# A change to a kernel

A Trainium2 kernel in raw Bass. Each change is traced through the code before it is run; then its result is given, and at the end why.

## The inputs

From the reference program:

~~~python
D_MODEL = 1024
BATCH = 1
SEQ = 256
DEPTH = 2
PLE_DIM = 256
DIFF_HEADS = 8
DIFF_HEAD_DIM = 64
DIFF_V_DIM = 2 * DIFF_HEAD_DIM
MLA_HEADS = 8
MLA_Q_RANK = 384
MLA_KV_RANK = 256
MLA_NOPE_DIM = 64
MLA_ROPE_DIM = 32
MLA_V_DIM = 64
ROPE_THETA = 10000.0
REL_BUCKETS = 32
REL_MAX_DIST = 128
DENSE_FF = 2816
N_EXPERTS = 8
TOP_K = 2
EXPERT_FF = 3584
EXPERT_BLOCK = 128
Q_BLOCK = 128
EPS = 1e-5
DEEPNORM_ALPHA = (2.0 * DEPTH) ** 0.25
DEEPNORM_BETA = (8.0 * DEPTH) ** -0.25
N_DENSE = (DEPTH + 1) // 2
N_MOE = DEPTH // 2
DIFF_Q_COLS = DIFF_HEADS * 2 * DIFF_HEAD_DIM
DIFF_K_COLS = DIFF_HEADS * 2 * DIFF_HEAD_DIM
DIFF_V_COLS = DIFF_HEADS * DIFF_V_DIM
GATE_COLS = 2 * D_MODEL
IN_SIZES = (DIFF_Q_COLS, DIFF_K_COLS, DIFF_V_COLS, MLA_Q_RANK, MLA_KV_RANK, MLA_ROPE_DIM, GATE_COLS)
IN_SPLIT_IDX = [sum(IN_SIZES[:j + 1]) for j in range(len(IN_SIZES) - 1)]
IN_COLS = sum(IN_SIZES)
GRID_W = 64
EPS_2 = 1e-6
A_HEADS = 8
A_KV_HEADS = 2
A_HEAD_DIM = 64
A_BLOCK = 128
def setup_inputs(seed=0):
    out = dict(first_inputs(seed))
    for name, value in second_inputs(seed + 1).items():
        if name != "x":
            out[name + "_2"] = value
    return out
def setup_inputs(seed=0):
    import zlib
    import numpy as np
    out = dict(_drawn_inputs(seed))
    spreads = {}
    factors = {'b_gate': 4.847,
     'diff_subln_g': 3.43,
     'mla_q_norm_g': 4.995,
     'mla_kv_norm_g': 7.088,
     'q_norm_g_2': 8.0,
     'k_norm_g_2': 8.0}
    for name, (base, spread) in spreads.items():
        noise = np.random.default_rng([zlib.crc32(name.encode()), seed]).standard_normal(out[name].shape)
        drawn = base * np.exp(spread * noise) if base else spread * noise
        out[name] = jnp.asarray(drawn.astype(out[name].dtype))
    for name, factor in factors.items():
        out[name] = (out[name] * factor).astype(out[name].dtype)
    return out
~~~

## The kernel

This version passes the check below. Parts that the changes do not touch are left out, as marked.

~~~python
import math
from contextlib import ExitStack
from dataclasses import dataclass
import concourse.bass as bass
from concourse import mybir
from concourse.alu_op_type import AluOpType as ALU
F32 = mybir.dt.float32
F32R = mybir.dt.float32r
I32 = mybir.dt.int32
I16 = mybir.dt.int16
ACT = mybir.ActivationFunctionType
AX = mybir.AxisListType
# ... lines 13 to 20 left out
JOINT = {("wo", 0, 1): "m0", ("wo", 1, 1): "m1", ("wo2", 0, 1): "f20", ("wo2", 1, 1): "f21", ("dn", 0, 1): "n1",
         ("dn", 1, 1): "out"}
# ... lines 23 to 44 left out
    def at(self, *key):
        if self.known is None:
            return None, 0
        return self.known[key]
    def counted(self):
        self.known, self.found, self.n = self.found, {}, {}
class Memory:
# ... lines 52 to 73 left out
    def first(self, t, hl, c):
# ... lines 75 to 77 left out
        with ExitStack() as c0:
# ... lines 79 to 81 left out
            with ExitStack() as c1:
# ... lines 83 to 105 left out
                self.w, self.wT = t("w", [128, 2, 384], F32, c1), t("wT", [128, 2, 384], F32, c1)
# ... lines 107 to 113 left out
        with ExitStack() as c0:
            self.y0 = t("y", [128, 2, 1024], F32, c0)
            with ExitStack() as c1:
                self.hT = hl("hT", [128, 22, 256], c1)
# ... lines 118 to 130 left out
    def moe(self, t, hl, c):
# ... lines 132 to 135 left out
        with ExitStack() as c0:
            self.gate, self.mask = t("gate", [128, 2, 8], F32, c0), t("mask", [128, 2, 8], F32, c0)
            self.pos, self.cnt = t("pos", [128, 2, 8], F32, c0), t("cnt", [1, 8], I32, c0)
            with ExitStack() as c1:
                self.lgt, self.rv = t("lgt", [128, 2, 8], F32, c1), t("rv", [128, 8], F32, c1)
                self.ky, self.oh = t("ky", [128, 2, 8], F32, c1), t("oh", [128, 2, 2, 8], F32, c1)
                self.mm, self.kx = t("mm", [128, 2, 2], F32, c1), t("kx", [128, 2], F32, c1)
                self.g12, self.tri = t("g12", [128, 3, 2], F32, c1), t("tri", [128, 2, 128], F32, c1)
            with ExitStack() as c1:
                self.fg1, self.fb1 = t("fg", [128, 1024], F32, c1), t("fb", [128, 1024], F32, c1)
            self.xs, self.iota = hl("xs", [128, 2, 1024], c0), t("iota", [128, 256], I16, c0)
            self.sel, self.selg = t("sel", [128, 2, 256], F32R, c0), t("selg", [128, 2, 256], F32, c0)
            self.selgT = t("selgT", [128, 2, 256], F32, c0)
            self.hTe, self.hb = hl("hTe", [128, 28, 256], c0), t("hb", [128, 2, 2, 512], F32, c0)
    def second(self, t, hl, c):
        with ExitStack() as c0:
            self.gm, self.odn = t("gm", [128, 4, 2, 512], F32, c0), t("odn", [128, 2, 8, 64], F32, c0)
            with ExitStack() as c1:
                self.bd = t("bd", [128, 2, 32], F32, c1)
                self.qkv = t("qkv", [128, 3, 2, 512], F32, c1)
                self.mk, self.ng = t("mk", [128, 16, 64], F32, c1), t("ng", [128, 64], F32, c1)
                with ExitStack() as c2:
                    self.grid(t, hl, c2)
                with ExitStack() as c2:
                    self.delta(t, c2)
            self.md, self.obT3 = t("md", [128, 2, 1024], F32, c0), hl("obT2", [128, 4, 256], c0)
            self.mT2 = hl("mT2", [128, 8, 256], c0)
        self.hT2 = hl("hT2", [128, 22, 256], c)
        self.cwf, self.sgf = t("cwf", [128, 44, 3], F32, c), t("sgf", [128, 4, 256], F32, c)
        self.ci = [t("ci0", [128, 4, 258], F32, c)]
        with ExitStack() as c0:
            self.gn, self.hrm = t("gn", [128, 1024], F32, c0), t("hrm", [128, 2, 1024], F32, c0)
        self.ci += [t("ci1", [128, 4, 258], F32, c)]
        self.co = [t(f"co{k}", [128, 4, 256], F32, c) for k in range(2)]
    def grid(self, t, hl, c):
        self.ob2 = t("ob2", [128, 2, 512], F32, c)
        self.sqd = t("sqd", [128, 16, 64], F32, c)
        self.sgd = self.sqd[:, :, :].rearrange("p (c k) n -> p c (k n)", c=4)
        with ExitStack() as c1:
            self.qk, self.sqa = t("qka", [128, 2, 10, 64], F32, c1), t("sqa", [128, 4, 320], F32, c1)
            self.gr, self.gg = t("gr", [128, 2, 2, 32], F32, c1), t("gga", [128, 2, 64], F32, c1)
            self.va = t("va", [128, 2, 2, 64], F32, c1)
            self.cw, self.cin = t("cw", [128, 12, 5], F32, c1), [t(f"cin{k}", [128, 4, 260], F32, c1) for k in range(2)]
            self.cv = t("cv", [128, 4, 256], F32, c1)
            self.al, self.sp = t("al", [128, 2, 16], F32, c1), t("sp", [128, 2, 16], F32, c1)
            self.kk2 = t("kk2", [128, 2, 2, 2, 64], F32, c1)
            self.qT2, self.kT2 = t("qT2", [128, 4, 256], F32, c1), t("kT2", [128, 2, 256], F32, c1)
            self.sg_, self.pT2 = t("sg_", [128, 2, 2, 512], F32, c1), t("pT2", [128, 2, 2, 512], F32, c1)
            self.mxg, self.smg = t("mxg", [128, 2, 4], F32, c1), t("smg", [128, 2, 4], F32, c1)
        self.oaT2 = hl("oaT2", [128, 4, 256], c)
    def delta(self, t, c):
        two = lambda name, shape: [t(f"{name}{d}", shape, F32, c) for d in range(2)]
        self.dsm, self.gt = t("sm4", [128, 4, 2, 16], F32, c), t("gt", [128, 2, 2, 8], F32, c)
        self.S = [[t(f"S{d}{k}", [128, 4, 64], F32, c) for k in range(2)] for d in range(2)]
# ... lines 190 to 199 stand in the diff
        self.split = None
        if form == "b":
            self.units = [(W, 0, kt, n0 + c, min(256, w - c)) for c in range(0, w, 256)]
        else:
            self.units = [(W, k, min(4, kt - k), n0, w) for k in range(0, kt, 4)]
class Plan:
    def __init__(self, a, m, lead=True):
        self.a, self.m, self.slot, self.gemms, self.order = a, m, {}, {}, []
        for i in range(2):
            self.mixer(i)
            self.ffn(i)
        for l in range(2):
            self.mixer2(l)
            self.ffn2(l)
        self.units, self.unit, self.end = [], {}, []
        held = set(JOINT.values())
        for step in self.order:
            late = step[0] in ("ln", "rms", "out") and step[1] in held
            if step[0] == "u":
                self.unit[step[1:]] = len(self.units)
                self.units.append(self.gemms[step[1]].units[step[2]])
                late = step[1] in JOINT and step[2] == len(self.gemms[step[1]].units) - 1
            self.end.append(len(self.units) + (step[0] == "soon") - late)
        self.split = {g.split for g in self.gemms.values()}
    def gemm(self, key, *args):
        self.gemms[key] = Gemm(*args)
        return [("u", key, j) for j in range(len(self.gemms[key].units))]
    def mixer(self, i):
        a, m = self.a, self.m
        W = a["w_in"][i]
        xt = [("xT", "x0", 4)] if i == 0 else [("xT", "f0", 1)]
        job = []
        for nm, n0 in (("q", 0), ("k", 1024)):
            for cb in range(2):
                job += self.gemm((nm, i, cb), "qkv", m.xT, W, "b", 8, n0 + 512 * cb, 512, xt)
        for cb in range(2):
            job += self.gemm(("v", i, cb), "qkv", m.xT, W, "a", 8, 2048 + 512 * cb, 512, xt)
        o = self.order
        far, bias = lambda *n: [("far", k) for k in n], lambda *n: [("bias", k) for k in n]
        cq = self.gemm(("cq", i), "mla", m.xT, W, "a", 8, 3072, 384, xt)
        ck = self.gemm(("ck", i), "mla", m.xT, W, "a", 8, 3456, 288, xt)
        uq = self.gemm(("uq", i, 0), "mla", m.cqT, a["w_uq"][i], "a", 3, 0, 512, [("cqT", i)])
        uq += self.gemm(("uq", i, 1), "mla", m.cqT, a["w_uq"][i], "a", 3, 512, 256, [("cqT", i)])
        ukv = self.gemm(("ukv", i, 0), "mla", m.ckT, a["w_ukv"][i], "a", 2, 0, 512, [("ckT", i)])
        ukv += self.gemm(("ukv", i, 1), "mla", m.ckT, a["w_ukv"][i], "a", 2, 512, 512, [("ckT", i)])
        if i == 1:
            self.gemms["cq", i].split = "f0"
        if i == 0:
            o += [("embed",)] + job[0:2] + [("tables",)] + job[2:4] + far(0, 1) + cq[0:1] + bias(0) + far(2) + [("angles",)] + cq[1:]
            o += bias(1) + far(3) + ck[0:1] + bias(2) + far(4) + ck[1:] + [("lnorm", i)]
            for k in range(3, 6):
# ... lines 251 to 253 left out
                o += [u] + bias(7 + k) + (far(9 + k) if k < 3 else [])
            o += bias(11) + [("rope", i)] + job[4:6] + [("qTm", i)]
            rest = job[6:]
        else:
            o += cq + ck + [("lnorm", i)] + job[0:2] + [("cT", i)] + job[2:3] + uq + ukv
            o += [("rope", i)] + job[3:5] + [("qTm", i)]
            rest = job[5:]
        o += [("ms", i, 0)]
        for hp in range(4):
            if hp < 3:
                o += [("ms", i, hp + 1)]
            if hp == 3:
                o += [("ds", i, 0)]
            n = len(rest) > 4 - hp
            o += rest[0:1] + [("mt", i, hp)] + rest[1:1 + n] + [("mp", i, hp)]
            del rest[0:1 + n]
        o += rest
        o += [("dstart", i)]
        job = []
        for cb in (2, 3, 0, 1):
            job += self.gemm(("g", i, cb), "gate", m.xT, W, "a", 8, 3744 + 512 * cb, 512, xt)
        for cb in range(2):
            job += self.gemm(("bo", i, cb), "gate", m.obT, a["w_branch_mla"][i], "a", 4, 512 * cb, 512, [("obT", i)])
        o += [("ds", i, 1), ("dw", i, 0)] + job[0:1]
        for h in range(8):
            if h < 7:
                o += [("dw", i, h + 1)]
            o += [("soon",)]
            if h:
                o += [("dp", i, h - 1)]
            o += [("dt", i, h)]
            if h < 6:
                o += [("ds", i, h + 2)]
            if h == 6:
                o += [("gates", i, 1)]
            if h < 7:
                o += job[h + 1:h + 2]
        o += [("dp", i, 7), ("dnorm", i)] + job[8:] + [("gates", i, 0)]
        o += [("oaT", i, 0), ("oaT", i, 4)]
        for cb in range(2):
            o += self.gemm(("bd", i, cb), "merge", m.oaT, a["w_branch_diff"][i], "a", 8, 512 * cb, 512,
                           [("oaT", i, 0), ("oaT", i, 4)])
        o += [("mT", i, 0), ("mT", i, 1)]
        for cb in range(2):
            o += self.gemm(("wo", i, cb), "merge", m.mT, a["w_out"][i], "a", 8, 512 * cb, 512,
                           [("mT", i, 0), ("mT", i, 1)])
        o += [("ln", f"m{i}")]
    def ffn(self, i):
        a, m, o = self.a, self.m, self.order
        xt = [("xT", f"m{i}", 1)]
        if i == 0:
            for cb in range(6):
# ... lines 306 to 312 stand in the diff
        for cb in range(2):
            o += self.gemm(("pg", i, cb), "ple", m.xT, a["w_ple_gate"][i], "a", 8, 512 * cb, 512, xt)
            o += self.gemm(("pp", i, cb), "ple", m.pTe if i == 0 else m.pTe1, a["w_ple_proj"][i], "a", 2, 512 * cb, 512,
                           [("pT", i)])
        if i == 1:
            self.moe(xt)
        o += [("ln", f"f{i}")]
    def moe(self, xt):
        a, m, o = self.a, self.m, self.order
        o += self.gemm(("rt",), "route", m.xT, a["router_w"][0], "a", 8, 0, 8, xt)
        o += [("route",), ("select", 0), ("gather", 0)]
        for ex in range(8):
            W1, W3, W2 = a["expert_w1"][0, ex], a["expert_w3"][0, ex], a["expert_w2"][0, ex]
            xg = [("xg", ex, half, d0) for half in range(2) for d0 in (0, 4)]
            o += [("gains",)] if ex == 7 else []
            o += [("begin", ex), ("turn", ex)]
            for cb in range(7):
                o += self.gemm(("e1", ex, cb), "moe", m.xT, W1, "m", 8, 512 * cb, 512, xg)
                if cb > 0:
                    o += [("across", ex, cb - 1)]
                o += self.gemm(("e3", ex, cb), "moe", m.xT, W3, "m", 8, 512 * cb, 512, xg)
                if cb == 5 and ex < 7:
                    o += [("select", ex + 1)]
            if ex < 7:
                o += [("gather", ex + 1)]
            o += [("across", ex, 6)]
            for cb in range(2):
                o += self.gemm(("e2", ex, cb), "moe", m.hTe, W2, "m", 28, 512 * cb, 512,
                               [("hTe", ex, c) for c in range(7)])
                if cb == 1:
                    o += [("scatter", ex, 0)]
            o += [("scatter", ex, 1), ("finish", ex)]
    def mixer2(self, l):
        a, m, o = self.a, self.m, self.order
        W = a["w_in_2"][l]
        o += [("rms", f"n{l}")]
        xt = [("xT", f"n{l}", 1)]
        din = []
        for j in range(3):
            din.append(self.gemm(("dc", l, j), "conv", m.xT, W, "b", 8, 768 + 512 * j, 512, xt))
        z = self.gemm(("z", l), "conv", m.xT, W, "a", 8, 2336, 512, xt)
        bd = self.gemm(("bd2", l), "conv", m.xT, W, "a", 8, 2304, 32, xt)
        job = []
        for col in range(4):
            job += self.gemm(("gm", l, col), "gate", m.xT, W, "a", 8, 2848 + 512 * col, 512, xt)
        o += [("cstart", l)]
        o += self.gemm(("qa", l), "grid", m.xT, W, "a", 8, 0, 512, xt)
        self.gemms["qa", l].split = f"n{l}"
        o += self.gemm(("ka", l), "grid", m.xT, W, "a", 8, 512, 256, xt)
# ... lines 362 to 377 stand in the diff
        o += [("mdT", l, 0), ("mdT", l, 1)]
        for cb in range(2):
            o += self.gemm(("wo2", l, cb), "merge2", m.mT2, a["w_out_2"][l], "a", 8, 512 * cb, 512,
                           [("mdT", l, 0), ("mdT", l, 1)])
    def delta(self, l, fill):
        o = self.order
        o += [("dd", l)]
        for t in range(2):
            o += [("kq", l, t), ("de", l, t, 0), ("de", l, t, 1), ("gram", l, t)]
        o += fill[0:1]
        for t in range(2):
            o += [("qkT", l, t, 0), ("qkT", l, t, 1)]
        o += fill[1:2]
        for step in range(2):
            K = [(l, step, d) for d in range(2)]
            o += [("t0",) + k for k in K]
            for k in range(1, 6):
                o += [("lq", k) + c for c in K]
                if step == 1 and k < 3:
                    o += [("s1", l, 0, d, k - 1) for d in range(2)]
                o += [("lu", k) + c for c in K]
                if step == 1 and k < 3:
                    o += [("s2", l, 0, d, k - 1) for d in range(2)]
            o += [("du",) + k for k in K]
        for n in range(2):
            o += [("s1", l, 1, d, n) for d in range(2)] + [("s2", l, 1, d, n) for d in range(2)]
        o += [("dend", l)] + fill[2:]
    def ffn2(self, l):
        a, m, o = self.a, self.m, self.order
        o += [("rms", f"f2{l}"), ("fstart", l)]
        xt = [("xT", f"f2{l}", 1)]
        for cb in range(6):
# ... lines 410 to 418 stand in the diff
    def __init__(self, k, e):
        self.e, self.p, self.m, self.a, self.c = e, k.plan, k.m, k.a, k.counts
        self.at = k.counts.at
        self.prev, self.next_unit, self.tiles = None, 0, 2
    def up(self, name, *keys):
        sem, by = self.c.up(name, *keys)
        self.prev = (sem, self.c.n[name])
        return sem, by
    def psum(self, *key):
        return self.m.ps[self.p.slot[key]]
    def run(self):
        order, j = self.p.order, 0
        while j < len(order):
            if order[j][0] == "begin":
                n = j
                while order[n][0] != "finish":
                    n += 1
                self.expert(order[j][1], j + 1, n)
                j = n
            else:
                self.step(j)
            j += 1
    def step(self, j):
        self.j = j
        self.ahead(min(self.p.end[j] + AHEAD, len(self.p.units)))
        self.do(self.p.order[j])
    def more(self):
        self.ahead(min(self.p.end[self.j] + 1 + AHEAD, len(self.p.units)))
    def ahead(self, n):
        while self.next_unit < n:
            self.weights(self.next_unit)
            self.next_unit += 1
    def weights(self, u):
        pass
    def expert(self, ex, j0, j1):
        state = self.state()
        n = dict(self.c.n)
        with self.e.If(self.count[ex] > 128):
            self.tiles = 2
            for j in range(j0, j1):
                self.step(j)
        self.restore(state)
        self.c.n = n
        with self.e.Else():
            self.tiles = 1
            for j in range(j0, j1):
                self.step(j)
    def state(self):
        return self.prev, self.next_unit
    def restore(self, state):
        self.prev, self.next_unit = state
class Tensor(Engine):
# ... lines 471 to 488 left out
    def do(self, step):
# ... lines 490 to 511 left out
        elif what == "qTm":
            self.e.wait_ge(*self.at("rope", a[0]))
            q4 = self.m.qr[:, :, :].rearrange("p t (h n) -> p t h n", h=8)
            for nm, src in (("q", q4), ("k", self.m.kk)):
                for h0 in (0, 4):
                    self.heads("mla", src, ("hT" + nm, a[0], h0), h0, 4, 96)
# ... lines 518 to 554 left out
        elif what == "ctr":
            self.conv_turn(*a)
        elif what == "gT":
            self.e.wait_ge(*self.at("grope", a[0], 1))
            self.grid_turn(a[0])
        elif what == "gs":
            self.grid_scores(*a)
        elif what == "gt":
            self.turn_scores("grid", self.m.sg_, ("gt",) + a, ("gexp",) + a, a[1] % 2, 4)
        elif what == "gp":
            self.grid_values(*a)
        elif what == "obT2":
            self.e.wait_ge(*self.at("ob2", a[0], 3))
            self.turned("grid", self.m.ob2, ("obT2",) + a, 0, 4)
        elif what in ("dd", "de", "kq", "gram", "qkT", "t0", "lq", "lu", "du", "s1", "s2"):
            self.delta(what, *a)
# ... lines 571 to 580 left out
    def joint(self, g):
# ... lines 582 to 585 left out
        for t in range(2):
            c = slice(t * 128, t * 128 + 128)
            for j in (n - 2, n - 1):
                u = self.p.unit[g, j]
                _, k0, kc, n0, w = self.p.units[u]
                if t == 0:
                    for need in G.needs[j:j + 1] if len(G.needs) == n else G.needs:
                        self.e.wait_ge(*self.at(*need))
# ... lines 594 to 602 left out
    def unit(self, g, j):
# ... lines 604 to 618 left out
        elif j == 0:
            for need in G.needs:
                self.e.wait_ge(*self.at(*need))
# ... lines 622 to 755 left out
    def diff_values(self, i, h):
# ... lines 757 to 761 left out
        e.wait_ge(*self.at("dwT", i, h))
        e.matmul(ps[:, 640:768], m.wT[:, b, 0:128], v(0), start=True, stop=False)
        e.matmul(ps[:, 640:768], m.wT[:, b, 128:256], v(1), start=False, stop=True)
        ins = e.matmul(ps[:, 512:640], m.wT[:, b, 256:384], v(0), start=True, stop=True)
# ... lines 766 to 820 left out
    def conv_turn(self, l, j):
        e, m = self.e, self.m
        key = ("ctr", l, j)
# ... lines 824 to 845 left out
    def grid_scores(self, l, hp):
# ... lines 847 to 849 left out
        ps = self.fill(("gs", l, hp), ("gs", l, hp))
# ... lines 851 to 855 left out
        ins.then_inc(*self.up("mm_grid", ("full", "gs", l, hp)))
    def grid_values(self, l, hp):
        e, m, b = self.e, self.m, hp % 2
        ps = self.fill(("gp", l, hp), ("ob2", l, hp))
        e.wait_ge(*self.at("gt", l, hp))
# ... lines 861 to 867 left out
        ins.then_inc(*self.up("mm_grid", ("full", "gp", l, hp)))
    def delta(self, what, *a):
        if what in ("dd", "de", "kq", "gram", "qkT"):
            self.delta_front(what, *a)
        elif what == "s1" or what == "s2":
            self.delta_scan(what, *a)
        else:
            self.delta_inverse(what, *a)
    def delta_front(self, what, l, t=0, d=0):
        e, m = self.e, self.m
        key = (what, l, t, d) if what in ("de", "qkT") else (what, l, t) if what != "dd" else (what, l)
# ... lines 879 to 932 left out
    def delta_inverse(self, what, *a):
# ... lines 934 to 954 left out
        else:
# ... lines 956 to 960 left out
            ps = self.fill(key, ("qdT",) + K)
# ... lines 962 to 973 left out
    def delta_scan(self, what, l, step, d, n):
# ... lines 975 to 977 left out
        S = m.S[d][(2 * step + n) % 2]
        before = (l, step, d, 0) if n else (l, 0, d, 1)
        half = lambda h: slice(64 * (h % 2), 64 * (h % 2) + 64)
        if what == "s1":
            if first:
                return
            if n == 0:
                e.wait_ge(*self.at("qdT", *K))
            e.wait_ge(*self.at("S", *before))
            self.on_state(("s1",) + K4, ("vn",) + K4, m.dwT[d], S, r)
            return
        if n == 0:
            e.wait_ge(*self.at("kd", *K))
        e.wait_ge(*(self.at("u", *K) if first else self.at("vn", *K4)))
        ps = self.fill(("s2",) + K4, ("od",) + K4)
        for h in range(8):
            ins = e.matmul(ps[half(h), h // 2 * 64:h // 2 * 64 + 64], m.kd[d][r, h * 64:h * 64 + 64],
                           m.u[d][r, h * 64:h * 64 + 64], start=True, stop=True)
        ins.then_inc(*self.up("mm_delta", ("full", "s2") + K4))
        for h in range(8):
            ins = e.matmul(ps[r, 512 + h * 64:512 + h * 64 + 64], m.qkT[t][d][r, h * 64:h * 64 + 64],
                           m.u[d][r, h * 64:h * 64 + 64], start=True, stop=True)
        ins.then_inc(*self.up("mm_delta", ("full", "o") + K4))
        if not first:
            self.on_state(("sq",) + K4, ("oq",) + K4, m.qdT[d], S, r)
# ... lines 1003 to 1012 left out
class Scalar(Engine):
# ... lines 1014 to 1024 left out
    def root(self, key):
        n = {"cq": (0, 2), "ck": (2, 4), "ln": (0, 1), "rms": (12, 13), "dn": (0, 16), "gn8": (0, 8), "gn2": (0, 2),
# ... lines 1027 to 1031 left out
    def do(self, step):
# ... lines 1033 to 1056 left out
        elif what == "qTm":
            for nm, dst in (("q", m.qTm), ("k", m.kTm)):
                for h0 in (0, 4):
                    self.heads("mla", ("hT" + nm, a[0], h0), dst, h0, 4, 96)
# ... lines 1061 to 1073 left out
        elif what == "dt":
            e.wait_ge(*self.at("full", "dt", *a))
            e.activation(m.wT[:, a[1] % 2, :], self.psum("dv", *a)[:, 0:384], ACT.Copy) \
                .then_inc(*self.up("a_diff", ("dwT",) + a))
# ... lines 1078 to 1083 left out
        elif what == "gates":
            c = slice(2 * a[1], 2 * a[1] + 2)
            e.wait_ge(*self.at("ev", "g", a[0], 2 * a[1] + 1))
            e.activation(m.g[:, c], m.g[:, c], ACT.Sigmoid).then_inc(*self.up("a_gate", ("gate",) + a))
        elif what == "dnorm":
            self.root(("dn", a[0]))
# ... lines 1090 to 1122 left out
        elif what == "silu":
            e.wait_ge(*self.at("tap", *a))
            e.activation(m.sgd, m.cv[:, :, :], ACT.Sigmoid).then_inc(*self.up("a_conv", ("tsg",) + a))
        elif what == "ctr":
            e.wait_ge(*self.at("full", "ctr", *a))
            e.activation(m.qkv[:, a[1]], bands(self.psum("ctr", *a)), ACT.Copy).then_inc(*self.up("a_conv", ("ctr",) + a))
        elif what == "gn":
            self.root((("gn8", "gn2")[a[2]],) + a[0:2])
        elif what == "gT":
# ... lines 1132 to 1135 left out
        elif what == "gs":
            self.soft("grid", m.sg_, m.mxg, m.smg, a[1] % 2, ((0, 0, 256), (1, 256, 256)), ("gmx",) + a, ("gexp",) + a)
        elif what == "gt":
            e.wait_ge(*self.at("full", "gt", *a))
            e.activation(m.pT2[:, a[1] % 2, :, :], bands(self.psum("gt", *a)), ACT.Copy) \
                .then_inc(*self.up("a_grid", ("gt",) + a))
        elif what == "obT2":
            self.high("grid", ("obT2",) + a, bands(self.psum("obT2", *a), 4), m.oaT2[0][:, :, :])
        elif what == "qknorm":
            self.root(("qk0", a[0]))
            self.root(("qk1", a[0]))
        elif what in ("dd", "de", "kq", "qkT", "t0", "lq", "du"):
            self.delta(what, *a)
# ... lines 1149 to 1154 left out
        elif what == "fend":
            self.convolved(a[0], 5, 1)
    def product(self, g, G):
        e, m, nm = self.e, self.m, g[0]
        if nm in ("bo", "bd", "wo", "w2", "w3", "pp", "e3", "oat", "od", "wo2", "dn"):
            if nm == "w3":
                cb, n = g[1], G.w // 128
                e.wait_ge(*self.at("ev", "w3", cb))
                e.activation(m.hT[0][:, 4 * cb:4 * cb + n, :],
                             m.tmp[:, 0:2 * G.w].rearrange("p (k n) -> p k n", n=256), ACT.Copy) \
                    .then_inc(*self.up("hi_ffn", ("hiT", "hT", cb)))
# ... lines 1166 to 1211 left out
        elif nm == "dc":
            if g[2] == 2:
                e.wait_ge(*self.at("tap", g[1], 0))
            e.activation(m.cin[g[2] % 2][:, :, 2:258], bands(ps, 4), ACT.Copy).then_inc(*self.up("a_conv", ("ev",) + g))
        elif nm == "z":
            e.activation(m.zs[:, :, :], bands(ps), ACT.Sigmoid).then_inc(*self.up("a_conv", ("zsg", g[1])))
# ... lines 1218 to 1237 left out
    def convolved(self, l, cb, k):
# ... lines 1239 to 1243 left out
        else:
            e.wait_ge(*self.at("fm", l, cb))
            e.activation(m.hT2[0][:, 4 * cb:4 * cb + n, :], m.co[1][:, 0:n, :], ACT.Copy) \
                .then_inc(*self.up("hi_ffn2", ("hiT", "hT2", l, cb)))
# ... lines 1248 to 1284 left out
    def rms(self, tag):
        l = int(tag[-1])
        g = ("dn", l - 1) if tag[0] == "n" else ("wo2", l)
# ... lines 1288 to 1309 left out
    def delta(self, what, *a):
        e, m = self.e, self.m
        d = a[-1]
        if what == "dd":
            ps = self.psum("dd", *a)
            e.wait_ge(*self.at("sm0", *a))
            e.activation(m.dsm[:, 1], m.dsm[:, 0], ACT.Exp)
            e.activation(m.dsm[:, 2], m.dsm[:, 2], ACT.Exp)
            for a_ in range(2):
                hp = slice(64 * a_, 64 * a_ + 64)
                for c in range(2):
                    src = ps[hp, 512 * c + 64:512 * c + 96].rearrange("p (t r a) -> p t r a", t=2, a=2)[:, :, :, a_]
                    ins = e.activation(m.gt[hp, c], src, ACT.Exp)
            ins.then_inc(*self.up("a_delta", ("sme",) + a))
        elif what == "de":
            e.wait_ge(*self.at("e1", *a))
            e.activation(m.E[d], m.E[d], ACT.Exp, scale=-1.0).then_inc(*self.up("a_delta", ("e2",) + a))
        elif what == "kq":
            self.copy(("kq",) + a, ("kq",) + a, m.W[a[1]][:, :, :], 0, 1024, 2)
        elif what == "qkT":
            self.copy(("qkT",) + a, ("qkT",) + a, m.qkT[a[1]][d][:, :], 0, 512)
        elif what == "t0":
            self.copy(("t0",) + a, ("TT",) + a, m.W[d][:, 1, :], 0, 512)
        elif what == "lq":
            self.copy(("lq",) + a, ("q",) + a, m.Q[d][:, :], 0, 512)
        elif what == "du":
            self.copy(("du",) + a, ("u",) + a, m.u[d][:, :], 0, 512)
            e.wait_ge(*self.at("full", "dT", *a))
            for nm, dst, o in (("wT", m.dwT[d], 0), ("qdT", m.qdT[d], 256)):
                src = bands(self.psum("dT", *a))[:, :, o:o + 256].rearrange("p c (r n) -> p c r n", r=4)
                e.activation(dst[:, :, :].rearrange("p r (c n) -> p c r n", c=2), src, ACT.Copy) \
                    .then_inc(*self.up("a_delta", (nm,) + a))
# ... lines 1342 to 1346 left out
class Vector(Engine):
# ... lines 1348 to 1367 left out
    def do(self, step):
# ... lines 1369 to 1428 left out
                     (ALL, ALL, ALL))
        elif what == "route":
            self.route()
        elif what == "select":
            self.select(a[0])
        elif what == "gather":
            for d0 in (0, 4):
                key = ("xg", a[0], 1, d0)
                e.wait_ge(*self.at("full", *key))
                e.tensor_copy(m.xT[1][:, d0:d0 + 4, :], bands(self.psum(*key), 4)).then_inc(*self.up("d_moe", key))
        elif what == "across":
            ex, cb = a
            n = 128 * self.tiles
            self.low("moe", ("hTe", ex, cb), bands(self.psum("ac", ex, cb), 4)[:, :, 0:n], m.hTe,
                     (ALL, slice(4 * cb, 4 * cb + 4), slice(0, n)))
        elif what == "scatter":
            yy = m.y1[:, :, 512 * a[1]:512 * a[1] + 512]
            e.wait_ge(*self.prev)
            e.wait_ge(*self.at("full", "sc", *a))
            e.tensor_tensor(yy, yy, bands(self.psum("sc", *a)), ALU.add).then_inc(*self.up("d_moe", ("y",) + a))
        elif what == "rms":
            self.rms(a[0])
        elif what == "out":
            for t in range(2):
                self.add_tile(("dn", 1, 1), t)
        elif what == "cstart":
            for k in range(2):
                e.memset(m.cin[k][:, :, 0:2], 0.0)
                ins = e.memset(m.cin[k][:, :, 258:260], 0.0)
            ins.then_inc(*self.up("d_conv", ("edges", a[0])))
        elif what == "tap":
            self.tap(*a)
        elif what == "silu":
            e.wait_ge(*self.at("tsg", *a))
            e.tensor_tensor(m.cv[:, :, :], m.cv[:, :, :], m.sgd, ALU.mult).then_inc(*self.up("d_conv", ("cv",) + a))
        elif what == "gn":
            self.grid_norm(*a)
        elif what == "gr":
            self.grid_rope(*a)
        elif what == "gs":
            b = a[1] % 2
            e.wait_ge(*self.at("full", "gs", *a))
            e.tensor_scalar(m.sg_[:, b], bands(self.psum("gs", *a)), 0.125, None, ALU.mult) \
                .then_inc(*self.up("d_grid", ("gs",) + a))
            self.maxima("grid", m.sg_, m.mxg, b, ((0, 0, 256), (1, 256, 256)), ("gmx",) + a)
        elif what == "gt":
            b = a[1] % 2
            e.wait_ge(*self.at("gexp", *a))
            e.reciprocal(m.smg[:, b, :], m.smg[:, b, :]).then_inc(*self.up("d_grid"))
        elif what == "gp":
            self.heads_out("grid", ("gp",) + a, m.smg, m.ob2, ("ob2",) + a)
# ... lines 1480 to 1486 stand in the diff
        elif what in ("dd", "de", "gram", "t0", "lu", "du"):
            self.delta(what, *a)
        elif what in ("s1", "s2"):
            self.delta_scan(what, *a)
        elif what == "dend":
            self.delta_end(a[0])
        elif what == "odT":
            self.low("merge2", ("odT",) + a, bands(self.psum("odT", *a), 4), m.obT3, (ALL, ALL, ALL))
        elif what == "mdT":
            self.low("merge2", ("mdT",) + a, bands(self.psum("mdT", *a), 4), m.mT2,
                     (ALL, slice(4 * a[1], 4 * a[1] + 4), ALL))
        elif what == "fstart":
            for k in range(2):
                e.memset(m.ci[k][:, :, 0:1], 0.0)
                ins = e.memset(m.ci[k][:, :, 257:258], 0.0)
            ins.then_inc(*self.up("d_ffn2"))
        elif what == "fend":
            self.convolve(a[0], 5, 1)
    def tables(self):
        e, m = self.e, self.m
        e.wait_ge(*self.at("ld", "pq"))
        e.wait_ge(*self.at("ld", "pk"))
        e.tensor_scalar(m.part[:, 0, :], m.pk[:, :], 12, None, ALU.arith_shift_right)
        e.tensor_scalar(m.part[:, 1, :], m.pk[:, :], 4095, None, ALU.bitwise_and)
        e.tensor_scalar(m.pqp[:, 0, :], m.pq[:, :], 12, None, ALU.arith_shift_right)
        e.tensor_scalar(m.pqp[:, 1, :], m.pq[:, :], 4095, None, ALU.bitwise_and).then_inc(*self.up("d_table"))
        e.wait_ge(*self.prev)
        e.tensor_copy(m.fk[:, :, :], m.part[:, :, :])
        e.tensor_copy(m.fq[:, :, :], m.pqp[:, :, :]).then_inc(*self.up("d_table"))
        e.wait_ge(*self.prev)
        n, lo = m.ge[0][:, 0:384], m.ge[1][:, 0:384]
        for k, o, q0, w in ((0, 0, 0, 256), (1, 256, 128, 128)):
            e.tensor_scalar(n[:, o:o + w], m.fk[:, 0, q0:q0 + w], m.fq[:, 0, k:k + 1], 4096.0, ALU.subtract, ALU.mult)
            ins = e.tensor_scalar(lo[:, o:o + w], m.fk[:, 1, q0:q0 + w], m.fq[:, 1, k:k + 1], None, ALU.subtract)
        ins.then_inc(*self.up("d_table"))
        e.wait_ge(*self.prev)
        e.tensor_tensor(n, n, lo, ALU.add).then_inc(*self.up("d_table"))
        e.wait_ge(*self.prev)
        e.tensor_scalar(m.nT[:, :], n, -1.0, 255.0, ALU.max, ALU.min).then_inc(*self.up("d_table", ("nT",)))
        e.wait_ge(*self.at("ld", "own"))
        e.wait_ge(*self.at("ld", "cmask"))
        e.wait_ge(*self.at("full", "step"))
        e.tensor_tensor(m.dt[:, :, :], self.psum("step")[:, 0:8].unsqueeze(1).broadcast_to([128, 4, 8]),
                        m.own[:, 0:4].unsqueeze(2).broadcast_to([128, 4, 8]), ALU.mult) \
            .then_inc(*self.up("d_table", ("dt",)))
    def put_bias(self, i):
        e, m, ps = self.e, self.m, self.psum("far", i)
        e.wait_ge(*self.at("full", "bias", i))
        if i < 8:
            k = slice(16 * i, 16 * i + 16)
            dst = m.bias[:, :, :].rearrange("p h (a n) -> p h a n", a=3)[:, :, 0:3:2, k]
# ... lines 1538 to 1579 left out
    def latent_norm(self, i):
        e, m = self.e, self.m
        e.wait_ge(*self.at("ev", "ck", i))
        for nm, dst, n, g, gn, o in (("cq", m.cq, 384, m.gq, "gq", 0), ("ck", m.ck, 256, m.gk, "gk", 2)):
# ... lines 1584 to 1589 left out
            e.wait_ge(*self.at("ld", gn, i))
# ... lines 1591 to 1670 left out
    def diff_norm(self, i):
# ... lines 1672 to 1679 left out
        self.rsqrt(("dn", i), r, r, 1.0 / 128, 1e-5, post=1.0 - (0.8 - 0.6 * math.exp(-0.3 * i)))
# ... lines 1681 to 1686 left out
    def layernorm(self, tag):
        e, m, x, i = self.e, self.m, self.m.x, int(tag[1])
        y = {"m": m.x, "f0": m.y0, "f1": m.y1}[tag if tag[0] == "f" else "m"]
        g, b, gn, bn = {"m": (m.lg, m.lb, "lg", "lb"), "f0": (m.fg, m.fb, "fg", "fb"),
# ... lines 1691 to 1694 left out
        for t in range(2):
# ... lines 1696 to 1704 left out
            if t == 0:
                e.wait_ge(*self.at("ld", gn, i))
# ... lines 1707 to 1732 left out
    def product(self, g, G):
# ... lines 1734 to 1753 left out
        elif nm == "bo":
            e.wait_ge(*self.at("gate", g[1], 1))
# ... lines 1756 to 1758 left out
        elif nm in ("bd", "od"):
            dst, gate = (m.m, m.g) if nm == "bd" else (m.md, m.gm)
            if nm == "bd":
                e.wait_ge(*self.at("gate", g[1], 0))
            e.wait_ge(*self.at("full", *g))
            e.tensor_tensor(dst[:, :, cols], bands(ps), gate[:, g[2]], ALU.mult).then_inc(*self.up("d_merge", ("ev",) + g))
            e.wait_ge(*self.prev)
            e.tensor_tensor(dst[:, :, cols], dst[:, :, cols], gate[:, 2 + g[2]], ALU.add) \
                .then_inc(*self.up("d_merge", ("m" if nm == "bd" else "md",) + g[1:]))
        elif nm in ("wo", "w2"):
# ... lines 1769 to 1772 left out
        elif nm in ("wo2", "dn"):
# ... lines 1774 to 1779 left out
        elif nm == "w3":
            cb, n = g[1], 2 * G.w
            e.wait_ge(*self.at("ev", "w1", cb))
            if cb:
                e.wait_ge(*self.at("hiT", "hT", cb - 1))
            e.wait_ge(*self.at("full", *g))
            e.tensor_tensor(m.tmp[:, 0:n], ps[:, 0:n], m.sgm[:, 0:n], ALU.mult).then_inc(*self.up("d_ffn", ("ev",) + g))
            self.low("ffn", ("hT", cb), m.tmp[:, 0:n].rearrange("p (k n) -> p k n", n=256), m.hT,
# ... lines 1788 to 1804 left out
        elif nm == "z":
            e.wait_ge(*self.at("zsg", g[1]))
            e.tensor_tensor(m.zs[:, :, :], bands(ps), m.zs[:, :, :], ALU.mult).then_inc(*self.up("d_conv", ("ev",) + g))
        elif nm == "oat":
# ... lines 1809 to 1812 left out
    def route(self):
# ... lines 1814 to 1848 left out
        e.tensor_tensor(m.gate[:, :, :], m.oh[:, 0, :, :], m.oh[:, 1, :, :], ALU.add)
# ... lines 1850 to 1859 left out
    def select(self, ex):
# ... lines 1861 to 1867 left out
        for t in range(2):
            e.tensor_scalar(m.selg[:, t, :], m.iota[:, :], m.pos[:, t, ex:ex + 1], m.gate[:, t, ex:ex + 1], ALU.is_equal,
# ... lines 1870 to 1873 left out
    def rms(self, tag):
        e, m = self.e, self.m
        l = int(tag[-1])
        g = ("dn", l - 1, 1) if tag[0] == "n" else ("wo2", l, 1)
        for t in range(2):
# ... lines 1879 to 1889 left out
            if t == 0:
                e.wait_ge(*self.at("ld", "gn", tag))
            e.scalar_tensor_tensor(m.hrm[:, t, :], m.x[:, t, :], r, m.gn[:, :], ALU.mult, ALU.mult) \
# ... lines 1893 to 1908 left out
    def tap(self, l, j, k):
        e, m, cin = self.e, self.m, self.m.cin[j % 2]
        if k == 0:
            if j == 0:
                e.wait_ge(*self.at("ld", "cw", l))
                e.wait_ge(*self.at("edges", l))
            else:
                e.wait_ge(*self.at("full", "ctr", l, j - 1))
            e.wait_ge(*self.at("ev", "dc", l, j))
        else:
            e.wait_ge(*self.at("tapped", l, j, k - 1))
        for c in range(4):
            wc = m.cw[:, 4 * j + c, k:k + 1]
            if k == 0:
                ins = e.tensor_scalar(m.cv[:, c, :], cin[:, c, 0:256], wc, None, ALU.mult)
            else:
                ins = e.scalar_tensor_tensor(m.cv[:, c, :], cin[:, c, k:k + 256], wc, m.cv[:, c, :], ALU.mult, ALU.add)
        ins.then_inc(*self.up("d_conv", ("tapped", l, j, k), ("tap", l, j)))
# ... lines 1927 to 1936 left out
    def grid_rope(self, l, t):
# ... lines 1938 to 1941 left out
        tb = lambda k: m.gr[:, t, k, :].rearrange("p (a n) -> p a n", a=2).unsqueeze(1).broadcast_to([128, 10, 2, 16])
        cs, sn = tb(0), tb(1)
        r = [m.sqa[:, k, :].rearrange("p (h a n) -> p h a n", h=10, a=2) for k in range(4)]
        if t == 0:
            e.wait_ge(*self.at("ld", "gr", l))
# ... lines 1947 to 1974 left out
    def delta(self, what, *a):
# ... lines 1976 to 1994 left out
            e.tensor_tensor(m.dsm[:, 3], m.dsm[:, 1], m.bd[:, :, 0:16], ALU.mult).then_inc(*self.up("d_delta", ("sm3", l)))
# ... lines 1996 to 2003 left out
            e.tensor_scalar(m.E[d], m.E[d], 0.0, None, ALU.max).then_inc(*self.up("d_delta", ("e1",) + a))
        elif what == "gram":
# ... lines 2006 to 2008 left out
            for d in range(2):
                e.wait_ge(*self.at("e2", *a, d))
                e.tensor_tensor(halves(m.A[t][d]), product(0), halves(m.E[d]), ALU.mult).then_inc(*self.up("d_delta", ("A0",) + a + (d,)))
                if t == 1:
                    e.wait_ge(*self.at("full", "qkT", l, 0, d))
# ... lines 2014 to 2031 left out
            e.tensor_tensor(w, w, ps[:, o:1024], ALU.subtract).then_inc(*self.up("d_delta", ("W",) + a))
        else:
# ... lines 2034 to 2037 left out
            e.tensor_tensor(m.R[d][:, :, 64:128], kh, wide(sm(3, t, d)), ALU.mult).then_inc(*self.up("d_delta", ("R",) + K))
            e.wait_ge(*self.at("full", "lu", 5, *K))
            e.tensor_tensor(heads(m.Q[d][:, :]), qh, wide(sm(1, t, d)), ALU.mult).then_inc(*self.up("d_delta", ("qf",) + K))
            e.tensor_tensor(heads(m.kd[d][:, :]), kh, wide(sm(2, t, d)), ALU.mult).then_inc(*self.up("d_delta", ("kd",) + K))
    def delta_scan(self, what, l, step, d, n):
# ... lines 2043 to 2047 left out
        if what == "s1":
# ... lines 2049 to 2056 left out
            e.tensor_tensor(new[:, :, :], old[:, :, :], m.gt[:, c, t, 4 * d:4 * d + 4].unsqueeze(2).broadcast_to([128, 4, 64]), ALU.mult) \
# ... lines 2058 to 2063 left out
            e.tensor_copy(new[:, :, :], sv).then_inc(*self.up("d_delta", ("S",) + K4))
        else:
            e.wait_ge(*self.at("sg", *K4))
            e.tensor_tensor(new[:, :, :], new[:, :, :], sv, ALU.add).then_inc(*self.up("d_delta", ("S",) + K4))
# ... lines 2068 to 2070 left out
            e.tensor_copy(oo, ps[r, 512:1024]).then_inc(*self.up("d_delta", ("od",) + K4))
        else:
            e.tensor_tensor(oo, oo, ps[r, 512:1024], ALU.add).then_inc(*self.up("d_delta", ("od",) + K4))
# ... lines 2074 to 2077 left out
    def delta_end(self, l):
# ... lines 2079 to 2086 left out
        e.tensor_tensor(of, of, m.zs[:, :, :], ALU.mult).then_inc(*self.up("d_delta", ("odn", l)))
    def convolve(self, l, cb, k):
# ... lines 2089 to 2094 left out
        if cb:
            e.wait_ge(*self.at("hiT", "hT2", l, cb - 1))
        for tap in range(3):
            e.wait_ge(*self.prev)
            for c in range(n):
                wc = m.cwf[:, 22 * k + 4 * cb + c, tap:tap + 1]
                if tap == 0:
                    ins = e.tensor_scalar(co[:, c, :], ci[:, c, 0:256], wc, None, ALU.mult)
                else:
                    ins = e.scalar_tensor_tensor(co[:, c, :], ci[:, c, tap:tap + 256], wc, co[:, c, :], ALU.mult, ALU.add)
# ... lines 2105 to 2108 left out
        else:
# ... lines 2110 to 2112 left out
            self.low("ffn2", ("hT2", l, cb), co[:, 0:n, :], m.hT2, (ALL, slice(4 * cb, 4 * cb + n), ALL))
class Pool(Engine):
# ... lines 2115 to 2139 left out
    def do(self, step):
# ... lines 2141 to 2159 left out
        elif what == "pT":
            i = a[0]
            if i == 0:
                e.wait_ge(*self.at("ev", "w2", 1))
# ... lines 2164 to 2182 left out
        elif what == "rms" and a[0] == "n0":
            e.wait_ge(*self.at("y", 7, 1))
            self.rows(("gn", "n0"), m.gn[:, :], w["norm_mix_g_2"][0:1, :], 1024)
        elif what == "mdT" and a[1] == 1:
            l = a[0]
            e.wait_ge(*self.at("md", *a))
            self.rows(("gn", f"f2{l}"), m.gn[:, :], w["norm_ffn_g_2"][l:l + 1, :], 1024)
        elif what == "fend" and a[0] == 0:
            e.wait_ge(*self.at("hT2", 0, 5))
            self.rows(("gn", "n1"), m.gn[:, :], w["norm_mix_g_2"][1:2, :], 1024)
        elif what == "cstart":
# ... lines 2194 to 2196 left out
            self.load(("gr", l), m.gr[:, :, :, :], w["c_grid"])
# ... lines 2198 to 2239 left out
class Sync(Engine):
# ... lines 2241 to 2243 left out
    def run(self):
# ... lines 2245 to 2252 left out
        e.wait_ge(*self.at("ev", "dn", 1, 0))
        for t in range(2):
            e.wait_ge(*self.at("ev", "dn", 1, 1, t))
# ... lines 2256 to 2294 left out
def constants():
# ... lines 2296 to 2308 left out
    for low in (True, False):
        for k in range(6):
            b = 1 << k
            blk = (i // (2 * b)) == (j // (2 * b))
            up, dn = (i, j) if low else (j, i)
            ms.append(blk & (up % (2 * b) >= b) & (dn % (2 * b) < b))
    dn = np.tile(np.stack(ms, 1).astype(f), (2, 1, 1))
# ... lines 2316 to 2321 left out
    return {"c_step": step, "c_own": own, "c_ident": np.eye(128, dtype=f), "c_invf": invf[None], "c_cmask": cm,
            "c_rev": np.arange(8, 0, -1).astype(f)[None], "c_grid": np.ascontiguousarray(grid),
            "c_tri": np.ascontiguousarray(tri), "c_iota": np.arange(256, dtype=np.int16)[None],
            "c_dn": np.ascontiguousarray(dn)}
# ... lines 2326 to 2346 left out
~~~

## The check

Each version is built for the chip and then run in the instruction-level simulator with its race detector on. The run must end, and the outputs must be finite and agree with the reference within bounds. A version can fail by a data race, a semaphore race, a deadlock, NaN or inf, wrong values, a read of memory that it has not written, or a refusal by the build. The simulator fills memory that was never written with NaN and refuses most reads of bytes that still belong to an earlier tile. The race detector takes semaphore waits and drains, with what follows from them, as order. Queue order serves between TensorE's matmuls and transposes, except in the row-tile case below; on another engine it does not order a compute instruction's write after an earlier compute instruction's read, whatever the distance. It also counts as data races, when nothing orders them, two engines on one PSUM bank and 32-partition quadrant, reads included; two matmuls from different row tiles of one tiling mode into one bank and quadrant; and two Pool instructions in which different Q7 cores both read or both write the same 16 partitions, the cores being counted from each operand's start partition. A wait on an engine's compute instruction covers its earlier compute instructions. Most reads of SBUF or PSUM bytes last written under another tensor's name are refused, padding included.

## Change 1, to the kernel above

~~~diff
--- before.py
+++ after.py
@@ -190,10 +190,10 @@
         self.R, self.W, self.Q = two("R", [128, 8, 128]), two("W", [128, 2, 512]), two("Q", [128, 512])
         self.E = [r[:, 0:4, :].rearrange("p a b -> p (a b)") for r in self.R]
         self.A = [[self.gm[:, 1, d, :] for d in range(2)], two("A", [128, 512])]
-        self.zs = t("zs", [128, 2, 512], F32, c)
         self.qkT = [[t(f"qkT{tt}{d}", [128, 512], F32, c) for d in range(2)] for tt in range(2)]
         self.u, self.dwT = two("u", [128, 512]), two("wT", [128, 4, 128])
         self.qdT, self.kd = two("qdT", [128, 4, 128]), two("kd", [128, 512])
+        self.zs = t("zs", [128, 2, 512], F32, c)
 class Gemm:
     def __init__(self, stage, x, W, form, kt, n0, w, needs=()):
         self.stage, self.x, self.form, self.kt, self.n0, self.w, self.needs = stage, x, form, kt, n0, w, needs
@@ -306,7 +306,8 @@
                 for nm, W in (("w1", a["dense_w1"][0]), ("w3", a["dense_w3"][0])):
                     o += self.gemm((nm, cb), "ffn", m.xT, W, "b", 8, 512 * cb, min(512, 2816 - 512 * cb), xt)
             for cb in range(2):
-                o += self.gemm(("w2", cb), "ffn", m.hT, a["dense_w2"][0], "a", 22, 512 * cb, 512, [("hT", 5)])
+                o += self.gemm(("w2", cb), "ffn", m.hT, a["dense_w2"][0], "a", 22, 512 * cb, 512,
+                               [("hT", c) for c in range(6)])
         else:
             o += [("yx",)]
         o += [("pT", i)]
@@ -362,16 +363,16 @@
         tap = lambda j, *k: [("tap", l, j, k_) for k_ in k]
         gs, gt, gp = ([(nm, l, hp) for hp in range(4)] for nm in ("gs", "gt", "gp"))
         u = din[0] + din[1] + job[0:4] + din[2] + bd + job[4:6]
+        oat = [self.gemm(("oat", l, cb), "gate", m.oaT2, a["w_o_attn_2"][l], "a", 4, 512 * cb, 512, [("obT2", l)])
+               for cb in range(2)]
         o += [u[0], ("gn", l, 0, 0), u[1], ("gn", l, 0, 1), ("gr", l, 0)]
-        o += [u[2], ("gn", l, 1, 0), u[3], ("gn", l, 1, 1), ("gr", l, 1), ("gT", l)]
-        o += [u[4], gs[0], u[5]] + tap(0, 0, 1) + [u[6], gs[1]] + tap(0, 2, 3) + [u[7], gt[0]] + tap(0, 4)
-        o += [u[8], ("silu", l, 0), gp[0], gs[2], gt[1], u[9], ("ctr", l, 0)] + tap(1, 0, 1) + [gp[1], u[10]] + tap(1, 2, 3)
-        o += [gs[3], gt[2], u[11]] + tap(1, 4) + [("silu", l, 1), gp[2], gt[3], u[12], ("ctr", l, 1)] + tap(2, 0, 1)
-        o += [gp[3], u[13]] + tap(2, 2, 3, 4) + [("obT2", l), ("silu", l, 2)]
-        for cb in range(2):
-            o += self.gemm(("oat", l, cb), "gate", m.oaT2, a["w_o_attn_2"][l], "a", 4, 512 * cb, 512, [("obT2", l)])
-            o += [("ctr", l, 2), ("qknorm", l)] if cb == 0 else []
-        self.delta(l, z + job[6:])
+        o += [u[2], ("gn", l, 1, 0), u[3], ("gn", l, 1, 1), ("gr", l, 1)]
+        o += [u[4], ("gT", l), u[5], gs[0], gs[1]] + tap(0, 0, 1) + [u[6], gt[0]] + tap(0, 2, 3)
+        o += [u[7], gp[0], gs[2]] + tap(0, 4) + [("silu", l, 0), u[8], gt[1], ("ctr", l, 0)] + tap(1, 0, 1)
+        o += [u[9], gp[1], gs[3]] + tap(1, 2, 3) + [u[10], u[11], gt[2]] + tap(1, 4) + [("silu", l, 1)]
+        o += [u[12], gp[2], gt[3], ("ctr", l, 1), ("qknorm", l)] + tap(2, 0, 1)
+        o += [u[13], gp[3]] + tap(2, 2, 3, 4) + [z[0], ("obT2", l), ("silu", l, 2), z[1], ("ctr", l, 2)]
+        self.delta(l, oat[0] + oat[1] + job[6:])
         o += [("odT", l)]
         for cb in range(2):
             o += self.gemm(("od", l, cb), "merge2", m.obT3, a["w_o_dn_2"][l], "a", 4, 512 * cb, 512, [("odT", l)])
@@ -410,9 +411,9 @@
             for k in range(2):
                 o += self.gemm(("up", l, cb, k), "ffn2", m.xT, a["w_up_2"][l], "b", 8, 2816 * k + 512 * cb,
                                min(512, 2816 - 512 * cb), xt)
-        o += [("fend", l)]
-        for cb in range(2):
-            o += self.gemm(("dn", l, cb), "ffn2", m.hT2, a["w_down_2"][l], "a", 22, 512 * cb, 512, [("hT2", l, 5)])
+        need = [("hT2", l, c) for c in range(6)]
+        dn = [self.gemm(("dn", l, cb), "ffn2", m.hT2, a["w_down_2"][l], "a", 22, 512 * cb, 512, need) for cb in range(2)]
+        o += dn[0][0:1] + [("fend", l)] + dn[0][1:] + dn[1]
         if l == 1:
             o += [("out", "out")]
 class Engine:
@@ -1480,7 +1481,7 @@
         elif what == "obT2":
             self.low("grid", ("obT2",) + a, bands(self.psum("obT2", *a), 4), m.oaT2, (ALL, ALL, ALL))
         elif what == "qknorm":
-            e.wait_ge(*self.at("ctr", a[0], 2))
+            e.wait_ge(*self.at("ctr", a[0], 1))
             for j, post in ((0, 0.125), (1, 1.0)):
                 self.head_norm("d_grid", (f"qk{j}", a[0]), m.qkv[:, j].rearrange("p t (h n) -> p (t h) n", n=64), 16, None,
                                m.sqd[:, :, :], 16 * j, 1.0, post, ("qkn", a[0]))
~~~

### Trace

1. Hunks in order.
 - `Memory.delta`: `zs` ([128,2,512] F32, 4096 B a partition) moves from between `A` and `qkT` to the end.
 - `ffn`: `w2` gets six needs `("hT", c)` instead of one.
 - `mixer2`: `oat` is built early and its two gemms move into `delta`'s `fill`. `z` moves out of `fill` to either side of `obT2`, `qknorm` moves before `tap(2, ...)`, and the grid and convolution steps are reordered.
 - `ffn2`: `dn` gets six needs, and its first unit moves before `fend`.
 - Vector `qknorm`: it waits on `ctr` 1 instead of `ctr` 2.

2. SBUF offsets, relative to the shared start of the two `c2` scopes in `second`, taking the scopes as stack allocation. The lines of `t` and `hl` themselves are left out.
 - Grid: `ob2` 0-4096, `sqd` 4096-8192. Inside `c1`: `qka` to 13312, `sqa` to 18432, `gr` to 18944, `gga` to 19456, `va` to 20480, `cw` to 20720, `cin` from 20736 to 29056, `cv` to 33152, `al`/`sp` to 33408, `kk2` to 35456, `qT2` to 39552, `kT2` to 41600, `sg_` to 49792, `pT2` to 57984, `mxg` to 58016, `smg` to 58048.
 - `oaT2 = hl(..., c)` comes after `c1` closes, so it starts at 8192. With 4-byte halves it covers 8192-12288 (high) and 12288-16384 (low).
 - Delta: `sm4` to 512, `gt` to 640, the four `S` to 4736, `R0` to 8832, `R1` to 12928, `W0` to 17024, `W1` to 21120, `Q` to 25216, `A` to 29312, `qkT` to 37504, `u` to 41600, `dwT` to 45696, `qdT` to 49792, `kd` to 53888, `zs` to 57984.

3. New `zs`, 53888-57984. It lies on `pT2[:,1]` and ends where `mxg` starts. Does the early `z` write hit live data? The last reader of `pT2[:,1]` is the `gp` 3 matmul, which precedes `z[0]` on TensorE. Matmuls complete in program order, and Scalar writes `zs` after the z product is full. `mxg` was read by Scalar before `gexp`, on which Tensor's `gt` waits before it reaches z. Both are ordered. At its old place `zs` would have lain on `cv`, still live for `silu` 2, so the move serves a purpose. This suspicion closes.

4. `w2` and `dn` needs. `w2` has kt = 22, so the k starts are 0, 4, 8, 12, 16, 20: six units. Six needs match `G.needs[j:j + 1] if len(G.needs) == n`, printed in `joint`. In `unit` the counterpart branch is left out, and only `elif j == 0` is shown. Unit 0 of `dn` needs `hT2` block 0, from `cb` 0, which is long done before `fend`. Unit 5 follows `fend`, which makes block 5. No cycle is visible.

5. `qknorm` on `ctr` 1. It reads `m.qkv[:, 0]` and `[:, 1]`, filled by `ctr` 0 and 1, so waiting on 1 covers both. Its scratch `sqd` shares bytes with `sgd`. Vector's `silu` 1 read of `sgd` increments `cv`. The `ctr` transpose presumably waits on that in the left-out lines 824 on. Scalar's `silu` 2 write of `sgd` waits `tap` of `(l, 2)`, incremented later on Vector than `qknorm`'s work. Nothing fails here in the printed lines.

6. Reordered convolution units. `din[2]` is u[8] and u[9]. Its Scalar evacuation waits `tap` `(l, 0)`, and the `tap(0, 4)` step stands before u[8], so that wait can be met. `gT` after u[4] still precedes `gs[0]`. `obT2` still follows `gp[3]`.

7. Moved `oat`. Each `oat` gemm is form "a" with kt = 4, so one unit each: `fill[0]` = `oat` 0, `fill[1]` = `oat` 1. Their operand is `m.oaT2`, bytes 8192-16384. In `delta` the order is `("dd", l)`, then for t = 0 and 1 `kq`, `de` 0, `de` 1, `gram`, and only then `o += fill[0:1]`. `oat` 1 comes after all the `qkT` steps. What do those steps write before the reads?
 - Scalar `kq`: `self.copy(..., m.W[a[1]][:, :, :], 0, 1024, 2)`. For t = 0 this fills `W0`, 12928-17024, covering `oaT2` bytes 12928-16384.
 - Vector and Scalar `de`: `m.E[d]`, a view of `R[d][:, 0:4, :]`. For d = 1 that is 8832-10880, inside the high half. If the halves were 2-byte, `oaT2` would span 8192-12288 and still contain this range.
 In the passing order `oat` came before `self.delta`, so `oaT2` was dead by then.

8. Could a wait hold delta's writes back until `oat` has read? No: the Tensor queue itself puts `kq`, `de` and `gram` before `oat` 0. The write of `W0` is enabled by the `full` increment of `kq`, not by anything after `oat`. Holding the writes for `oat` would need an edge from a later Tensor instruction back to an earlier one's consumer, and neither Scalar line shows one. `gram`'s matmul operands are in left-out lines 879-932. Its Vector step waits `e2` for each d, so E is produced in this stretch.

9. What does `oat` 0 then meet? Its need is only `("obT2", l)`, satisfied before delta began. The high half at 8832-10880 was last written under `R1`, and the low half from 12928 up under `W0`. The check refuses most reads of bytes last written under another tensor's name. If `gram` multiplies the turned copies in `W`, Tensor must have waited on that copy, making the overwrite ordered before the read on every schedule.

10. Is there also a race? The t = 1 `E[1]` write on Scalar has no printed order against `oat` 0's read of the same bytes, since only Vector's `gram` waits `e2`. So a data race report is possible beside the refusal. The `W0` overwrite does not need one: it precedes the read in the dataflow.

11. Weighing. `zs`, the new needs, early `dn` and `qknorm` show no fault in the printed lines. The moved `oat` reads `oaT2` after delta's `W0` and `R1` have taken its bytes in layer l = 0. The forecast is a refused read of another tensor's bytes, with a race over the t = 1 `E` write the second candidate. The reservation is the unseen allocator, though the nesting of the `ExitStack` scopes points to this overlap.

Verdict before the run: it reads memory that it has not written, or goes out of bounds (chance of passing: 7 in 100).

### Result

The version failed with a data race.

~~~text
RaceCondition: Single-core race (core 0)
READ(oaT2h_149) without proper synchronization with prior op WRITE(R1_158) which is DVE instruction #1386, but this READ is only synchronized with DVE instructions through #1383.
Prior Instruction I-10078 : DVE TensorTensor wait:S[mm_delta]>=8 out=[dt.float32@R1_158_set:[[1024, 128], [1, 512]]] in=[dt.float32@ps0_set:[[1024, 128], [1, 512]], dt.float32@sm4_151_set+24:[[128, 128], [1, 8], [0, 64]]] op=AluOpType.subtract  update:S[d_delta]++1
Current Instruction I-33438 :  PE Matmult out=[dt.float32@ps2_set:[[1024, 128], [1, 512]]] in=[dt.float32r@whi0_6_set+512:[[2048, 128], [1, 512]], dt.float32r@oaT2h_149_set+256:[[1024, 128], [1, 128]]] start_tensor_calc=False stop_tensor_calc=False tile_size=(128, 128) tile_position=(0, 0) 
Prior Instruction Traceback:
  File
~~~

## Trying a fix

Steps 7 and 10 found it: DVE #1386 writes `R1_158` as `E[1]`, with `sm4_151_set+24` marking t = 1, d = 1, while `oat`'s read of `oaT2h_149` covers DVE only through #1383. `oaT2` needs bytes that delta writes only after `oat`, as `u`, `dwT` and `qdT`.

~~~diff
--- before.py
+++ after.py
@@ -180,8 +180,10 @@
             self.al, self.sp = t("al", [128, 2, 16], F32, c1), t("sp", [128, 2, 16], F32, c1)
             self.kk2 = t("kk2", [128, 2, 2, 2, 64], F32, c1)
-            self.qT2, self.kT2 = t("qT2", [128, 4, 256], F32, c1), t("kT2", [128, 2, 256], F32, c1)
-            self.sg_, self.pT2 = t("sg_", [128, 2, 2, 512], F32, c1), t("pT2", [128, 2, 2, 512], F32, c1)
-            self.mxg, self.smg = t("mxg", [128, 2, 4], F32, c1), t("smg", [128, 2, 4], F32, c1)
-        self.oaT2 = hl("oaT2", [128, 4, 256], c)
+            self.qT2 = t("qT2", [128, 4, 256], F32, c1)
+            with ExitStack() as c2:
+                self.kT2 = t("kT2", [128, 2, 256], F32, c2)
+                self.sg_, self.pT2 = t("sg_", [128, 2, 2, 512], F32, c2), t("pT2", [128, 2, 2, 512], F32, c2)
+                self.mxg, self.smg = t("mxg", [128, 2, 4], F32, c2), t("smg", [128, 2, 4], F32, c2)
+            self.oaT2 = hl("oaT2", [128, 4, 256], c1)
     def delta(self, t, c):
         two = lambda name, shape: [t(f"{name}{d}", shape, F32, c) for d in range(2)]
~~~

`oaT2` moves to about 39536-47728, over `kT2` and `sg_`, whose readers finish before `obT2` is full. In delta those bytes are `u`, `dwT` and `qdT0`, written after `du` or `dT` matmuls that follow both `oat` gemms on TensorE. No peak grows and `zs` stays clear. Unseen allocation padding and a later fault, such as the early `dn` unit or PSUM slots, remain risks, smaller than the evidence for the move. Chance of passing: 77 in 100.

The patched version passed the check.

The run confirms that with `oaT2` moved the race is gone and nothing further shows; it was not run on a chip. The patch cures the fault: the bytes now go to `u`, `dwT` and `qdT`, whose first printed writes follow both `oat` gemms. It adds no wait and gives up no part of the change. The exact offsets still rest on the unseen allocator, and the early `dn` unit was tested only with the rest.

## Why change 1 failed

A read and a write of the same bytes on two engines need an order made by waits or drains; the check's race rule asks for it. Making `oat` wait for the write would not help here, since the bytes would still hold delta's scratch. Before the change `oat` preceded all of delta on TensorE, whose matmuls complete in program order. A chip would be harmed: attention output is read from bytes that delta overwrites (not run).

The trace in hindsight. Steps 7 and 10 reached the overlap and even the t = 1 `E[1]` write; the ranking in steps 9 and 11 failed. Step 9 held the `W0` overwrite to be ordered before the read "on every schedule" on the condition that `gram` multiplies `W`, which is not printed. Step 11 built its forecast of a refusal on the `W0` and `R1` overwrites together, without asking whether the first overlapping read was ordered after the latest write of its bytes. Step 10 then called the race only "possible".

The first reads should have been followed. k = 0, t = 0 reads 8192 to 8704, in the second half of `R0`, which `E` does not cover. k = 1, t = 0 starts at 9216, inside `E[1]`, whose last writers are the instructions of the `de` step with t = 1 and d = 1, on Vector and then Scalar. The printed waits on `e2` stand on Vector, and `oat` needs only `("obT2", l)`. So the unordered pair is met there, before any low-half read of `W0`, if the high half is multiplied first.

Step 10 looked only at Scalar's write of `E[1]`; the message names Vector's subtract, an earlier write of the same bytes in the same `de` step.

The patched version shows neither step 10's race nor step 9's refusal.

To carry over. When a gemm moves past the start of a phase whose scratch reuses its operand's bytes, map its first reads to the new tenants and look for a wait on the latest writer. If that wait is missing and that write is likely to have run before the read, forecast the race above a refusal for stale ownership.
